# A change to a kernel

A Trainium2 kernel in raw Bass. Each change is traced through the code before it is run; then its result is given, and at the end why.

## The inputs

From the reference program:

~~~python
D_MODEL = 1024
BATCH = 1
SEQ = 512
DEPTH = 2
N_MIXERS = 2
N_RWKV_LAYERS = (DEPTH + 1) // 2
N_ATTN_LAYERS = DEPTH // 2
RWKV_HEAD_SIZE = 64
RWKV_HEADS = D_MODEL // RWKV_HEAD_SIZE
RWKV_DECAY_LORA = max(32, int(round(1.8 * D_MODEL ** 0.5 / 32)) * 32)
RWKV_AAA_LORA = max(32, int(round(1.8 * D_MODEL ** 0.5 / 32)) * 32)
RWKV_MV_LORA = max(32, int(round(1.3 * D_MODEL ** 0.5 / 32)) * 32)
RWKV_GATE_LORA = max(32, int(round(0.6 * D_MODEL ** 0.8 / 32)) * 32)
RWKV_LN_EPS = 64e-5
ATTN_HEAD_DIM = 64
ATTN_HEADS = D_MODEL // ATTN_HEAD_DIM
DILATION_PAIRS = ((128, 1), (512, 4), (2048, 16))
N_GROUPS = len(DILATION_PAIRS)
BAND_BLOCK = max(w // d for w, d in DILATION_PAIRS)
NUM_BUCKETS = 32
MAX_DISTANCE = max(w for w, _ in DILATION_PAIRS)
NEG_INF = -1e30
D_FF = -(-8 * D_MODEL // (3 * 256)) * 256
RMS_EPS = 1e-6
kernel_name = "hybrid_rwkv7_dilated_attn_trunk"
~~~

The reference program's inputs, by name, type and shape:

~~~text
x: float32 [1, 512, 1024]
mix_norm: float32 [2, 1024]
ffn_norm: float32 [2, 1024]
ffn_w_in: float32 [2, 1024, 5632]
ffn_w_out: float32 [2, 2816, 1024]
rwkv_mu: float32 [1, 6, 1024]
rwkv_w_rkv: float32 [1, 3, 1024, 1024]
rwkv_w0: float32 [1, 1024]
rwkv_w1: float32 [1, 1024, 64]
rwkv_w2: float32 [1, 64, 1024]
rwkv_a0: float32 [1, 1024]
rwkv_a1: float32 [1, 1024, 64]
rwkv_a2: float32 [1, 64, 1024]
rwkv_v0: float32 [0, 1024]
rwkv_v1: float32 [0, 1024, 32]
rwkv_v2: float32 [0, 32, 1024]
rwkv_g1: float32 [1, 1024, 160]
rwkv_g2: float32 [1, 160, 1024]
rwkv_k_k: float32 [1, 1024]
rwkv_k_a: float32 [1, 1024]
rwkv_r_k: float32 [1, 1024]
rwkv_ln_w: float32 [1, 1024]
rwkv_ln_b: float32 [1, 1024]
rwkv_w_o: float32 [1, 1024, 1024]
attn_w_qkv: float32 [1, 1024, 9216]
attn_q_gain: float32 [1, 3, 64]
attn_k_gain: float32 [1, 3, 64]
attn_w_o: float32 [1, 1024, 1024]
rel_bias: float32 [32, 48]
~~~

## The kernel

This version passes the check below. Parts that the changes do not touch are left out, as marked.

~~~python
import math
from contextlib import ExitStack
import numpy as np
import concourse.bass as bass
from concourse import mybir
F32 = mybir.dt.float32
F32R = mybir.dt.float32r
ALU = mybir.AluOpType
ACT = mybir.ActivationFunctionType
P = 128
S = 512
D = 1024
KC = D // P
HD = 64
NHP = D // P
NT = S // P
# ... lines 17 to 34 left out
PAN_WO1 = PAN_QKV + 9 * NHP
# ... lines 36 to 41 left out
N_LEV = 6
# ... lines 43 to 46 left out
def shape_constants():
# ... lines 48 to 52 left out
    c[:, C_HEAD:C_HEAD + P] = same(HD)
    c[:, C_MEAN:C_MEAN + P] = same(HD) / float(HD)
# ... lines 55 to 57 left out
    for e in range(2):
        flipped = (col % 2 == 1) & (row == col - 1)
        plain = (row % 2 == 1) & (col == row - 1)
        c[:, C_FIRST + e * CH:C_FIRST + (e + 1) * CH] = -1.0 * np.where((i // CH == e)[:, None], flipped, plain)
# ... lines 62 to 97 left out
O_X = O_RSTD + S
O_A = O_X + KC * S
O_B = O_A + 2 * KC * S
TOTAL = 53120
# ... lines 102 to 113 left out
assert O_E + 384 <= TOTAL
# ... lines 115 to 148 left out
assert O_YC + S <= TOTAL and O_NT0 >= O_B + 2 * KC * S
O_NT1 = O_A
O_FT = O_A + 6 * S
O_XG = O_B
O_HD = O_XG + 2 * KC * S
assert O_HD + 2 * FC * S <= TOTAL
O_QR = O_A + 6 * S
O_QS = O_QR + 2 * S
O_QQ = O_QS + S
O_VR = O_QQ + S
O_BIAS = O_VR + S
O_OA = O_BIAS + 2 * S
O_DF = O_OA + S
O_DW = O_DF + S
assert O_DW + S <= O_B
O_O = O_HD
# ... lines 165 to 173 stand in the diff
    with ExitStack() as ctx:
        def windows(dtype, name, cuts):
            seen = []
            for at, end in zip(cuts, cuts[1:]):
                with ExitStack() as placed:
                    if at:
                        placed.enter_context(nc.sbuf_tensor(f"before_{name}{at}", [P, at], dtype))
                    seen.append((at, end, placed.enter_context(nc.sbuf_tensor(f"{name}{at}", [P, end - at], dtype))))
            return seen
        def window(seen, off, n, lo, hi):
            for at, end, tensor in seen:
                if at <= off < end:
                    return tensor[lo:hi, off - at:off - at + n]
        as_f32, as_f32r = windows(F32, "f", F_CUTS), windows(F32R, "r", R_CUTS)
        ctx.enter_context(nc.sbuf_tensor("whole_map", [P, TOTAL], F32))
        banks = [ctx.enter_context(nc.psum_tensor(f"bank{i}", [P, 512], F32)) for i in range(8)]
# ... lines 190 to 196 left out
        def f(off, n=S, lo=0, hi=P):
            return window(as_f32, off, n, lo, hi)
        def r(off, n=S, lo=0, hi=P):
            return window(as_f32r, off, n, lo, hi)
        def rf(off, n=S, lo=0, hi=P):
            return r(off, n, lo, hi).bitcast(F32)
        def con(c, n=P, lo=0, hi=P):
            return f(O_CON + c, n, lo, hi)
        def vec(name, k, lo=0, hi=P):
            return f(O_PV + VECS.index(name) * KC + k, 1, lo, hi)
        def kol(c, lo=0, hi=P):
            return f(O_PV + c, 1, lo, hi)
# ... lines 209 to 215 left out
        MIX_HI = [O_XM, O_A + KC * S, O_XM + 2 * KC * S, O_XM, O_XM + 2 * KC * S, O_XX]
# ... lines 217 to 229 left out
        T_WO1 = T_QKV + 9 * NHP
# ... lines 231 to 241 left out
        assert len(PANEL_AT) == N_PAN
        def each_iteration(uses):
            return [(name, k + ahead) for k in range(-1, NHP + 1) for name, ahead in uses
                    if 0 <= k + ahead < NHP]
        SIDE = {0: [("w", 1), ("kk", 1), ("b_tr", 0), ("bonus", 1), ("akv", 0), ("mean", -1), ("var", -1),
                    ("first", 1), ("bsc", 1), ("ksc", 1), ("g", -1)],
                1: [("a", 1), ("v_tr", 0), ("a_tr", 0), ("k_tr", 0), ("akv", 0), ("first", 1), ("bsc", 1), ("ksc", 1)]}
        SIDE_TURN = {b: {use: n for n, use in enumerate(each_iteration(SIDE[b]))} for b in SIDE}
        def side_read(eng, b, name, hp):
            eng.wait_ge(s[f"bank{b}_free"], SIDE_TURN[b][name, hp] + 1)
        def projected(eng):
            for b in range(2):
                eng.wait_ge(s[f"tile_free{b}"], PAN_WO0 // 2)
# ... lines 255 to 267 stand in the diff
            if name == "lse":
                return base(hp + 1) + (8 if hp < NHP - 1 else 1)
            if name == 8:
                return base(hp + 1)
            return base(hp) + (name + 1 + (name == 7) if hp else name)
        def att_read(eng, b, name, hp):
            eng.wait_ge(s[f"bank{b}_free"], att_turn(b, name, hp) + 1)
        NORM_ACC = [O_TMP + 2 * S] + [x + 5 * S for x in NORM_TMP]
        def p_of(t):
            if t < T_OUT0:
                return t
# ... lines 279 to 289 left out
        def _(sp):
            for k in range(KC):
                sp.dma_start(hk(k), xT[k * P:(k + 1) * P, :]).then_inc(s[f"x_in{k}"], 16)
                if k == 0:
                    sp.dma_start(f(O_CON, 512), const[:, 0:512]).then_inc(s["con_in"], 16)
                    sp.dma_start(f(O_PV, N_PV), pvec).then_inc(s["con_in"], 16)
            def panel(p):
                if p >= RAW:
                    sp.wait_ge(s["w_lo"], p - RAW + 1)
                sp.dma_start(f(O_RAW + p % RAW * 1024, 1024), stream[p]).then_inc(s[f"w_raw{p % RAW}"], 16)
            for p in range(PAN_WO0 + RAW):
                panel(p)
                if p == 1:
                    sp.dma_start(f(O_OH, 3 * 384, 0, 33), const[0:33, C_OH:C_OH + 3 * 384]).then_inc(s["oh_in"], 16)
                    sp.dma_start(f(O_REL, 48, 0, 33), rel33).then_inc(s["oh_in"], 16)
            full(sp, PAN_WO0 - 1)
            sp.dma_start(f(O_CM, N_CM), const[:, C_SCORE:C_OH]).then_inc(s["mask_in"], 16)
            def gate_weights(hp):
                if hp >= 2:
                    sp.wait_ge(s["a_ps"], hp - 1)
                sp.dma_start(f(O_LWA + hp % 2 * 2 * P, 2 * P).rearrange("p (l n) -> p l n", l=2),
                             lora_out[:, 0:2, hp * P:(hp + 1) * P]).then_inc(s[f"lwa_in{hp % 2}"], 16)
            def output_gate_weights(hp):
                if hp >= 2:
                    sp.wait_ge(s["g_ps"], hp - 1)
                sp.dma_start(f(O_LWG + hp % 2 * 2 * P, 2 * P).rearrange("p (l n) -> p l n", l=2),
# ... lines 316 to 320 left out
            sp.wait_ge(s["bias_dma"], 48)
            for g in range(3):
                rows = bias_rows[g * 16 * 384:(g + 1) * 16 * 384]
                copies = bias_copies[g * 16 * P * 384:(g + 1) * 16 * P * 384]
                sp.dma_start(copies.rearrange("(h i u) -> h i u", h=16, i=P),
                             bass.AP(tensor=rows.tensor, offset=g * 16 * 384, ap=[[384, 16], [0, P], [1, 384]]))\
                    .then_inc(s["bias_rep"], 16)
            gate_weights(2)
            for hp in range(2, NHP):
                if hp + 1 < NHP:
                    gate_weights(hp + 1)
                output_gate_weights(hp)
            side_read(sp, 0, "bonus", NHP - 1)
            sp.wait_ge(s["v_tr"], NHP)
            for k in range(KC):
                sp.dma_start(xk(k), xT[k * P:(k + 1) * P, :]).then_inc(s["x_again"], 16)
# ... lines 337 to 350 stand in the diff
                        sp.dma_start(f(O_BIAS + h * S + at, width), src).then_inc(s[f"bias_in{h}"], 16)
            out_k = out.rearrange("(k p) t -> k p t", p=P)
            for m in range(KC):
                sp.wait_ge(freed(T_OUT1 + m), (T_OUT1 + m) // 2 + 1)
                sp.dma_start(out_k[m], xk(m)).then_inc(s["out_done"], 16)
            sp.wait_ge(s["out_done"], 16 * KC)
        @block.tensor
        def _(pe):
            def mm(out, lhsT, rhs, start=True, stop=True):
                return nc.tensor.matmul(out, lhsT, rhs, start=start, stop=stop, skip_group_check=True)
            def flip(out, in_):
                return nc.tensor.transpose(out, in_, con(C_ID))
            def product(t, q0, rhs_hi, rhs_lo, chunks, gate=None, gate0=0):
# ... lines 364 to 366 left out
                for j in range(chunks):
# ... lines 368 to 374 left out
                    mm(bank[:, :], w_hi, rhs_hi(j), j == 0, False)
                    mm(bank[:, :], w_hi, rhs_lo(j), False, False)
                    last = mm(bank[:, :], w_lo, rhs_hi(j), False, j == chunks - 1)
                    if col == 7 or j == chunks - 1:
                        last.then_inc(s["dense"], 1)
            def norm_sum(n):
# ... lines 381 to 383 left out
                mm(NORM_SUM[:, :], con(C_ONES), f(NORM_ACC[n])).then_inc(s["norm_ps"], 1)
# ... lines 385 to 387 left out
            for j in range(6):
                first = t
                while t < MIX_END[j]:
                    product(t, 8 * t, lambda c, j=j: mix_hi(j, c), lambda c, j=j: mix_lo(j, c), KC,
                            "mix_lo" if t == first else None, KC * j)
                    t += 1
            pe.wait_ge(s["oh_in"], 32)
            for g in range(3):
                if g:
                    pe.wait_ge(s["bias_sb"], g)
                mm(banks[6][0:16, 0:384], f(O_REL + 16 * g, 16, 0, 33),
# ... lines 399 to 402 left out
            def half(off, e, n=CH):
                return f(off, n, CH * e, CH * (e + 1))
            def chunk(off, hp, width, q, e):
                return off + hp % 2 * 4 * width + q * width + e * CH
            def gates(hp):
# ... lines 408 to 410 left out
                mm(banks[0][:, :], f(lw, P, 0, LORA), f(O_TW, S, 0, LORA)).then_inc(s["w_ps"], 1)
                fill(1, "a", hp)
                mm(banks[1][:, :], f(lw + P, P, 0, LORA), f(O_TA, S, 0, LORA)).then_inc(s["a_ps"], 1)
            def key_norm_sum(hp):
                fill(0, "kk", hp)
                pe.wait_ge(s["kk_sq"], hp + 1)
                mm(banks[0][:, :], con(C_HEAD), f(O_Q1)).then_inc(s["kk_ps"], 1)
            def bonus_sum(hp):
                fill(0, "bonus", hp)
                pe.wait_ge(s["rk"], hp + 1)
                mm(banks[0][:, :], con(C_HEAD), f(O_Q1)).then_inc(s["bonus_ps"], 1)
            def value_flip(hp):
                fill(1, "v_tr", hp)
                for q in range(NT):
                    last = flip(banks[1][:, q * P:(q + 1) * P], f(O_X + hp * S + q * P, P))
                last.then_inc(s["v_tr"], 1)
            def removal_flip(hp):
                fill(1, "a_tr", hp)
                pe.wait_ge(s["ar_a"], hp + 1)
                for q in range(NT):
                    last = flip(banks[1][:, q * P:(q + 1) * P], f(chunk(O_AR, hp, 2 * P, q, 0), P))
                last.then_inc(s["a_tr"], 1)
            def b_flip(hp):
                fill(0, "b_tr", hp)
                pe.wait_ge(s["bt"], hp + 1)
                for q in range(NT):
                    last = flip(banks[0][:, q * P:(q + 1) * P], f(chunk(O_BT, hp, P, q, 0), P))
                last.then_inc(s["b_tr"], 1)
            def k_flip(hp):
                fill(1, "k_tr", hp)
                pe.wait_ge(s["kt"], hp + 1)
                for q in range(NT):
                    last = flip(banks[1][:, q * P:(q + 1) * P], f(chunk(O_KT, hp, P, q, 0), P))
                last.then_inc(s["k_tr"], 1)
            def first_inverse(hp):
                for h in range(2):
                    fill(h, "first", hp)
                pe.wait_ge(s["ar_a"], hp + 1)
                pe.wait_ge(s["bt"], hp + 1)
                for q in range(NT):
# ... lines 451 to 453 left out
                    for e in range(2):
                        for h in range(2):
                            mm(to(e, h, e), b(e, h), a(e, h))
                        for h in range(2):
                            last = mm(to(e, h, 1 - e), a(e, h), b(e, h))
                last.then_inc(s["first_ps"], 1)
            def b_scores(hp):
# ... lines 461 to 465 left out
                for q in range(NT):
# ... lines 467 to 469 left out
                    for e in range(2):
                        for h in range(2):
                            mm(to(1 - e, h, 0), b(e, h), ar(e, h, 0))
                        for h in range(2):
                            last = mm(to(e, h, 1), b(e, h), ar(e, h, 1))
                last.then_inc(s["bsc_ps"], 1)
            def k_scores(hp):
# ... lines 477 to 481 left out
                for q in range(NT):
                    for e in range(2):
                        for h in range(2):
                            last = mm(banks[h][CH * e:CH * (e + 1), q * P:(q + 1) * P],
# ... lines 486 to 488 left out
            def score(off, hp, h, q, part):
                return off + hp % 2 * 2 * S + h * S + q * P + part * CH
            def block64(off, h, q):
                return off + h * 4 * CH + q * CH
            def a_k_v(hp):
# ... lines 494 to 498 left out
                for q in range(NT):
                    for h in range(2):
                        for e in range(2):
                            last = mm(banks[e][CH * e:CH * (e + 1), (h * 4 + q) * CH:(h * 4 + q + 1) * CH],
                                      half(score(O_KU, hp, h, q, 0), e), half(O_VTOK + q * P + h * HD, e))
# ... lines 504 to 506 left out
            def off_diagonal(hp, n):
# ... lines 508 to 516 left out
                for q in range(NT):
                    for h in range(2):
                        for e in range(2):
                            last = mm(banks[2 + e][CH * e:CH * (e + 1), (h * 4 + q) * CH:(h * 4 + q + 1) * CH],
                                      half(score(O_BU, hp, h, q, 0), 1 - e), half(block64(tu(hp, e), h, q), 1 - e))
                last.then_inc(s["x_ps"], 1)
            def next_inverse(hp, n):
# ... lines 524 to 527 left out
                for q in range(NT):
                    for h in range(2):
# ... lines 530 to 532 left out
                        if n < N_LEV - 1:
                            for e in range(2):
                                mm(to(e, 1 - e), u(e), x(e))
                        for e in range(2):
                            last = mm(to(e, e), x(e), u(e))
                last.then_inc(s["u_ps"], 1)
            def solve(hp):
# ... lines 540 to 542 left out
                for q in range(NT):
                    for h in range(2):
                        for e in range(2):
                            last = mm(banks[2 + 2 * h + e][CH * e:CH * (e + 1), q * P:(q + 1) * P],
                                      half(block64(tu(hp, e), h, q), e), half(O_YY + h * S + q * P, e, P))
                last.then_inc(s["z_ps"], 1)
            def transitions(hp):
# ... lines 550 to 554 left out
                for q in range(NT):
                    token = lambda off, e, h: half(off + q * P + h * HD, e)
                    pq = lambda e, h, n: half(O_PQ + h * S + q * P + n * HD, e)
                    unit = lambda e: half(O_CON + C_ID + e * CH, e)
                    to = lambda e, h, n: banks[2 + e][HD * h:HD * (h + 1), q * P + n * HD:q * P + (n + 1) * HD]
                    for e, h in quarters:
                        mm(to(e, h, 0), pq(e, h, 0), token(O_BTOK, e, h), q == 0, False)
                    for e, h in quarters:
                        mm(to(e, h, 0), unit(e), unit(e), False, False)
                    for e, h in quarters:
                        mm(to(e, h, 1), token(O_BTOK, e, h), pq(e, h, 1), False, False)
                    for e, h in quarters:
                        last = mm(to(e, h, 1), token(O_KTOK, e, h), token(O_VTOK, e, h), False, True)
                last.then_inc(s["gh_ps"], 1)
            def readout(hp):
                quarters = [(e, h) for h in range(2) for e in range(2)]
                for q in range(NT):
                    pq = lambda e, h, n: half(O_PQ + h * S + q * P + n * HD, e)
                    to = lambda e, h, n: banks[4 + e][HD * h:HD * (h + 1), (n * 4 + q) * CH:(n * 4 + q + 1) * CH]
                    for e, h in quarters:
                        mm(to(e, h, 0), pq(e, h, 0), half(score(O_BU, hp, h, q, 1), e), q == 0, False)
                    for e, h in quarters:
                        mm(to(e, h, 1), pq(e, h, 1), half(score(O_BU, hp, h, q, 1), e), False, False)
                    for e, h in quarters:
                        last = mm(to(e, h, 1), half(O_VTOK + q * P + h * HD, e), half(score(O_KU, hp, h, q, 1), e),
                                  False, True)
                last.then_inc(s["ry_ps"], 1)
            def walk(hp, c):
# ... lines 583 to 592 left out
                if c < NCH - 1:
                    mm(banks[7][:, 0:P], f(O_GT + c * P, P), state).then_inc(s["s_ps"], 1)
                last = mm(banks[6][:, c * CH:(c + 1) * CH], state, f(O_R2 + c * CH, CH))
                if c == NCH - 1:
                    last.then_inc(s["y_ps"], 1)
            def mean(hp):
                fill(0, "mean", hp)
                pe.wait_ge(s["y_sb"], hp + 1)
                mm(banks[0][:, :], con(C_MEAN), f(O_Y)).then_inc(s["mean_ps"], 1)
            def variance(hp):
                fill(0, "var", hp)
                pe.wait_ge(s["y_sq"], hp + 1)
                mm(banks[0][:, :], con(C_MEAN), f(O_Y)).then_inc(s["var_ps"], 1)
            def output_gate(hp):
# ... lines 607 to 609 left out
                mm(banks[0][:, :], f(lw, P), f(O_TG), True, False)
                mm(banks[0][:, :], f(lw + P, P, 0, GLORA - P), f(O_TG + S, S, 0, GLORA - P),
                   False, True).then_inc(s["g_ps"], 1)
            projected(pe)
            for k in range(-1, NHP + 1):
                here, after, before = 0 <= k < NHP, k + 1 < NHP, k >= 1
# ... lines 616 to 677 left out
            for m in range(KC):
                product(T_WO0 + m, 8 * (PAN_WO0 + m), lambda c: r(O_A + c * S), lambda c: r(O_A + (KC + c) * S),
# ... lines 680 to 691 left out
            def qkv(hp, g, kind):
                return O_QN + (hp % 2 * 6 + g * 2 + kind) * S
            def fill_att(b, name, hp):
                if att_turn(b, name, hp):
                    pe.wait_ge(s[f"bank{b}_free"], att_turn(b, name, hp))
            def projection_aux(hp, i):
                g, kind = divmod(i, 3)
                fill_att(4, i, hp)
                if kind < 2:
                    pe.wait_ge(s["q_sq"], 6 * hp + 2 * g + kind + 1)
                    mm(banks[4][:, :], con(C_HEAD), f(O_QQ)).then_inc(s["aux_ps"], 1)
                else:
                    pe.wait_ge(freed(T_QKV + 9 * hp + i), (T_QKV + 9 * hp + i) // 2 + 1)
# ... lines 705 to 726 stand in the diff
            def flip_probs(hp, h, g):
                fill_att(5, (h, g), hp)
                pe.wait_ge(s[f"probs{h}"], 8 * hp + (4 if g < 2 else 8))
# ... lines 730 to 739 stand in the diff
                if g == 0:
                    att_read(pe, 4, 2, hp)
                for j, (kind, q, e) in enumerate(GROUPS[g]):
                    if kind == "A":
# ... lines 744 to 758 stand in the diff
                last.then_inc(s["lse_ps"], 1)
            for it in range(NHP + 1):
                a = it - 1
                for i in range(9):
                    if it < NHP:
# ... lines 764 to 788 stand in the diff
                        KC, "att_lo" if m == 0 else None)
            norm_sum(3)
            feed_forward(1, T_IN1, PAN_IN1, T_OUT1, PAN_OUT1, None)
        @block.scalar
        def _(act):
            A = nc.scalar.activation
            ahead = [0]
            def exp_ln_tables():
                nc.scalar.preload_act_table_set("natural_log_exp_and_others")
            def split_high(panel):
                while ahead[0] <= min(panel, N_PAN - 1):
# ... lines 800 to 832 left out
            OUT = {PAN_R + k: (O_A + k * S, ACT.Copy) for k in range(KC)}
            OUT.update({PAN_K + k: (O_A + (KC + k) * S, ACT.Copy) for k in range(KC)})
# ... lines 835 to 837 left out
            for t in range(PAN_WO0):
                split_high(t + LEAD)
                for i in MIXED_AT.get(t, []):
                    round_mixed(i)
                full(act, t)
                off, func = OUT[t]
                A(f(off), banks[t % 2][:, :], func).then_inc(freed(t), 1)
# ... lines 845 to 856 left out
            def half(off, e, n=S):
                return f(off, n, CH * e, CH * (e + 1))
            def key_squares(hp):
                if hp:
                    act.wait_ge(s["bonus_ps"], hp)
                A(f(O_Q1), f(O_A + (KC + hp) * S), ACT.Square, scale=vec("k_k", hp)).then_inc(s["kk_sq"], 1)
# ... lines 863 to 890 left out
            def keep_removal(hp):
                side(1, (s["a_tr"], hp + 1), bc(f(O_YY, 2 * S), (S, 2), (P, NT), (1, HD)),
                     in_=banks[1][:, :].rearrange("p (q h n) -> p h q n", q=NT, h=2), scale=-1.0)
# ... lines 894 to 897 left out
            def keep_a_k_v(hp):
                for e in range(2):
                    side(e, (s["akv_ps"], hp + 1),
                         bc(f(O_YY + HD, 2 * S - HD, CH * e, CH * (e + 1)), (S, 2), (P, NT), (1, HD)),
                         in_=banks[e][CH * e:CH * (e + 1), :].rearrange("p (h q n) -> p h q n", h=2, q=NT))
            def keep_inverse(hp, n):
                act.wait_ge(s["u_ps"], (N_LEV - 1) * hp + n)
                lo, hi = (0, P) if n < N_LEV - 1 else (0, CH)
                A(f(O_TU + hp % 2 * 2 * S, S, lo, hi), banks[4][lo:hi, :], ACT.Copy).then_inc(s["u0_sb"], 1)
# ... lines 907 to 910 left out
            def keep_transitions(hp):
# ... lines 912 to 914 left out
                for e in range(2):
                    if e:
                        act.wait_ge(s["h_sb"], 4 * hp + 2)
                    for h in range(2):
                        lo = HD * h
                        A(bc(f(O_GT + e * P + lo, NCH * P - e * P - lo, lo, lo + HD), (2 * P, NT), (1, HD)),
                          banks[2 + e][lo:lo + HD, :].rearrange("p (q j) -> p q j", q=NT)[:, :, 0:HD], ACT.Copy)\
                            .then_inc(s["g_sb"], 1)
            def keep_readout(hp):
                act.wait_ge(s["ry_ps"], hp + 1)
                for e in (1, 0):
                    if e == 0:
                        act.wait_ge(s["r2_sb"], 2 * hp + 1)
                    A(bc(f(O_Y + e * CH, S - e * CH), (P, NT), (1, CH)),
                      banks[4 + e][:, 4 * CH:8 * CH].rearrange("p (q i) -> p q i", q=NT), ACT.Copy)\
# ... lines 930 to 939 left out
            def output_high(hp):
                side_read(act, 0, "g", hp)
                A(r(O_A + hp * S), f(O_YC), ACT.Copy).then_inc(s["yo_hi"], 1)
            projected(act)
            for it in range(2):
                act.wait_ge(s["zeroed"], it + 1)
            for k in range(-1, NHP + 1):
                here, after, before = 0 <= k < NHP, k + 1 < NHP, k >= 1
# ... lines 948 to 1005 left out
            def squares(hp, i):
                g, kind = divmod(i, 3)
                if kind < 2:
# ... lines 1009 to 1012 left out
                    A(f(O_QQ), f(O_QR + n % 2 * S), ACT.Square).then_inc(s["q_sq"], 1)
            def projection_aux(hp, i):
                g, kind = divmod(i, 3)
                act.wait_ge(s["aux_ps"], 9 * hp + i + 1)
                if kind < 2:
# ... lines 1018 to 1020 left out
                    free(A(f(O_QS), banks[4][:, :], ACT.Ln, bias=kol(K_EPS), scale=1.0 / HD), 4)
                    att_read(act, 4, i, hp)
                    A(f(O_QS), f(O_QS), ACT.Exp, scale=-0.5).then_inc(s["q_rs"], 1)
                else:
                    free(A(f(O_VT + (hp % 2 * 3 + g) * S), banks[4][:, :], ACT.Copy), 4)
            def exps(hp, h, half):
                sm = O_SM + 40 * h
                act.wait_ge(s[f"neg_max{h}"], 2 * hp + half + 1)
                for n in range(4 * half, 4 * half + 4):
                    first = P if n == 0 else 0
                    tile = f(O_P + h * 4 * S + n * 2 * P + first, 2 * P - first)
                    A(tile, tile, ACT.Exp, bias=f(sm + 8 + n, 1), accum_out=f(sm + 16 + n, 1))\
                        .then_inc(s[f"exp{h}"], 1)
                if hp:
                    act.wait_ge(s["lse_ps"], hp)
# ... lines 1036 to 1045 stand in the diff
                att_read(act, 7, None, hp)
                A(r(O_O + hp * S), f(O_DF), ACT.Copy).then_inc(s["att_hi"], 1)
            exp_ln_tables()
            for it in range(NHP + 1):
                a = it - 1
# ... lines 1051 to 1056 stand in the diff
                    if a < 0:
                        continue
                    if i == 0:
# ... lines 1060 to 1078 stand in the diff
            combine(NHP - 1)
            residual(2, T_WO1)
            feed_forward(1, T_IN1, T_OUT1)
            for m in range(KC):
                split_high(p_of(T_OUT1 + m) + LEAD)
        @block.vector
        def _(dve):
            V = nc.vector
            TT, STT, TS = V.tensor_tensor, V.scalar_tensor_tensor, V.tensor_scalar
            ahead = [0]
            def split_low(panel):
# ... lines 1090 to 1095 left out
            def add_squares(i, sq, acc, first):
                dve.wait_ge(s["sq"], i + 1)
                if first:
# ... lines 1099 to 1121 left out
            def differences(first, last):
                for k in range(first, last):
# ... lines 1124 to 1134 left out
            for t in range(PAN_WO0):
# ... lines 1136 to 1144 left out
                for i in MIXED_AT.get(t, []):
                    mix(i)
                for i in MIXED_AT.get(t, []):
# ... lines 1148 to 1150 left out
            def half(off, e, n=S):
                return f(off, n, CH * e, CH * (e + 1))
# ... lines 1153 to 1161 left out
            def unit_key(hp):
# ... lines 1163 to 1165 left out
                STT(f(O_KK), f(O_A + (KC + hp) * S), vec("k_k", hp), f(O_RN), ALU.mult, ALU.mult).then_inc(s["kk"], 1)
            def bonus_terms(hp):
                dve.wait_ge(s["kp"], hp + 1)
                dve.wait_ge(s["kk_ps"], hp + 1)
                STT(f(O_Q1), f(O_A + hp * S), vec("r_k", hp), f(O_KS), ALU.mult, ALU.mult).then_inc(s["rk"], 1)
# ... lines 1171 to 1182 left out
            def score_masks(hp, name, off):
                dve.wait_ge(s[f"{name}_ps"], hp + 1)
                for h in range(2):
                    free(TT(bc(f(off + hp % 2 * 2 * S + h * S), (P, NT), (1, P)),
                            banks[h][:, :].rearrange("p (q i) -> p q i", q=NT),
                            bc(f(O_CM, P), (0, NT), (1, P)), ALU.mult), h)
            def first_masks(hp):
                dve.wait_ge(s["first_ps"], hp + 1)
                for h in range(2):
                    free(TT(bc(f(O_TU + hp % 2 * 2 * S + h * 4 * CH, S + 4 * CH), (S, 2), (CH, NT), (1, CH)),
                            banks[h][:, :].rearrange("p (e q i) -> p e q i", e=2, q=NT),
                            bc(f(O_CM + C_FIRST - C_SCORE, P), (CH, 2), (0, NT), (1, CH)), ALU.mult), h)
# ... lines 1195 to 1201 left out
            def keep_inverse(hp, n):
                dve.wait_ge(s["u_ps"], (N_LEV - 1) * hp + n)
                lo, hi = (0, P) if n < N_LEV - 1 else (CH, P)
                V.tensor_copy(f(O_TU + hp % 2 * 2 * S + S, S, lo, hi), banks[5][lo:hi, :]).then_inc(s["u1_sb"], 1)
# ... lines 1206 to 1209 left out
            def transitions(hp):
                dve.wait_ge(s["gh_ps"], hp + 1)
                for e in (1, 0):
                    n = NT - e
                    if e == 0:
                        dve.wait_ge(s["g_sb"], 4 * hp + 2)
                    for h in range(2):
                        lo = HD * h
                        ps = banks[2 + e][lo:lo + HD, :].rearrange("p (q j) -> p q j", q=NT)
                        TT(bc(f(O_HB + e * P + lo, NCH * P - e * P - lo, lo, lo + HD), (2 * P, n), (1, HD)),
                           ps[:, 0:n, HD:P],
                           bc(f(scale_at(hp) + e, 8 - e, lo, lo + HD), (2, n), (0, HD)), ALU.mult)\
                            .then_inc(s["h_sb"], 1)
            def readout(hp):
                dve.wait_ge(s["ry_ps"], hp + 1)
                for e in range(2):
# ... lines 1226 to 1228 left out
                    TT(bc(f(O_R2 + e * CH, S - e * CH), (P, NT), (1, CH)),
                       banks[4 + e][:, 0:4 * CH].rearrange("p (q i) -> p q i", q=NT),
                       bc(ar, (2 * P, NT), (1, CH)), ALU.add).then_inc(s["r2_sb"], 1)
# ... lines 1232 to 1254 left out
            for k in range(-1, NHP + 1):
                here, after, before = 0 <= k < NHP, k + 1 < NHP, k >= 1
# ... lines 1257 to 1364 left out
            def take_projection(hp, i):
# ... lines 1366 to 1368 left out
                if kind < 2:
# ... lines 1370 to 1372 left out
                    out, in0, in1 = f(O_QR + n % 2 * S), banks[t % 2][:, :], f(O_RSTD)
# ... lines 1374 to 1377 left out
                    if g:
                        out = by_residue(O_VR)
                        in0 = in0.rearrange("p (i r) -> p i r", r=4)
                        in1 = in1.rearrange("p (i r) -> p i r", r=4)
                TT(out, in0, in1, ALU.mult).then_inc(freed(t), 1)
            def by_residue(off):
                return bc(f(off), (1, P), (P, 4))
            def norm_projection(hp, i):
                g, kind = divmod(i, 3)
                if kind < 2:
# ... lines 1388 to 1394 stand in the diff
                        STT(by_residue(to), bc(f(O_QR + n % 2 * S), (4, P), (1, 4)), gain,
                            bc(f(O_QS), (4, P), (1, 4)), ALU.mult, ALU.mult).then_inc(s["qk_norm"], 1)
                    else:
# ... lines 1398 to 1408 stand in the diff
                    w = 2 * P - first
                    ins = V.tensor_tensor_reduce(
                        out=f(O_P + h * 4 * S + n * 2 * P + first, w), in0=banks[b][:, e * 2 * P + first:(e + 1) * 2 * P],
                        in1=f(O_BIAS + h * S + (0 if pair < 2 else 2 * P) + first, w), scale=1.0, scalar=-3.0e38,
                        op0=ALU.add, op1=ALU.max, accum_out=f(O_SM + 40 * h + n, 1))
# ... lines 1414 to 1427 stand in the diff
                else:
                    TT(f(sm + 32, 4), f(sm, 4), f(sm + 32, 4), ALU.add).then_inc(s[f"lse{h}"], 1)
                dve.wait_ge(s["inv_sum"], inv)
                for n in range(4):
                    first = P if n == half == 0 else 0
                    tile = f(O_P + h * 4 * S + (4 * half + n) * 2 * P + first, 2 * P - first)
                    TS(tile, tile, f(sm + 24 + n, 1), None, ALU.mult).then_inc(s[f"probs{h}"], 1)
# ... lines 1435 to 1441 stand in the diff
                att_read(dve, 4, "lse", hp)
                TT(f(O_DF), f(O_DF), f(O_DW), ALU.mult).then_inc(s["o_step"], 1)
                dve.wait_ge(s["o_step"], 2 * hp + 2)
                att_free(TT(pr(O_DF), pr(O_DF), ob, ALU.add), 7)
            def combine_low(hp):
                dve.wait_ge(s["att_hi"], hp + 1)
                TT(r(O_O + (KC + hp) * S), f(O_DF), rf(O_O + hp * S), ALU.subtract).then_inc(s["att_lo"], 1)
            TS(f(O_SM + 90, 3), f(O_PV + len(VECS) * KC, 3), HD ** -0.5, None, ALU.mult).then_inc(s["q_gain"], 1)
            dve.wait_ge(s["q_gain"], 1)
            dve.wait_ge(s["rstd"], 3)
            for it in range(NHP + 1):
                a = it - 1
                for i in range(9):
                    if it < NHP:
                        split_low(p_of(T_QKV + 9 * it + i) + LEAD)
                        take_projection(it, i)
                        if i:
                            norm_projection(it, i - 1)
                    if a < 0:
                        continue
# ... lines 1462 to 1474 stand in the diff
            feed_forward(1, T_IN1, T_OUT1)
            for m in range(KC):
                split_low(p_of(T_OUT1 + m) + LEAD)
                t = T_OUT1 + m
                full(dve, t)
                TT(xk(m), banks[t % 2][:, :], xk(m), ALU.add).then_inc(freed(t), 1)
        @block.gpsimd
        def _(pool):
            TT, TS = nc.gpsimd.tensor_tensor, nc.gpsimd.tensor_scalar
            STT = nc.gpsimd.scalar_tensor_tensor
# ... lines 1485 to 1493 left out
            def ar(hp, n):
                return bc(f(O_AR + hp % 2 * 2 * S + n * P, 2 * S - n * P), (2 * P, NT), (CH, 2), (1, CH))
            def ep(n):
                return bc(f(O_EP + n, NCH * (CH + 1) - n), (2 * (CH + 1), NT), (CH + 1, 2), (1, CH))
            def by_chunk(off):
                return bc(f(off), (P, NT), (CH, 2), (1, CH))
            def by_eight(off):
                return bc(f(off), (CH, NCH), (1, CH))
            def gate_key(hp):
# ... lines 1503 to 1507 left out
                TT(f(O_KS), f(O_KS), f(O_A + (KC + hp) * S), ALU.mult).then_inc(s["kp"], 1)
# ... lines 1509 to 1514 left out
            def scaled_receptance(hp):
# ... lines 1516 to 1518 left out
                TT(ar(hp, 1), by_chunk(O_A + hp * S), ep(1), ALU.mult).then_inc(s["ar_r"], 1)
# ... lines 1520 to 1532 left out
            def first_units(hp):
                for b in range(2):
                    side_read(pool, b, "first", hp)
# ... lines 1536 to 1552 left out
            def output_low(hp):
                pool.wait_ge(s["yo_hi"], hp + 1)
                TT(r(O_A + (KC + hp) * S), f(O_YC), rf(O_A + hp * S), ALU.subtract).then_inc(s["yo_lo"], 1)
            for k in range(-1, NHP + 1):
                after, before = k + 1 < NHP, k >= 1
# ... lines 1558 to 1570 left out
def kernel(**inputs):
# ... lines 1572 to 1582 left out
    qkv = a["attn_w_qkv"][0].reshape(D, 9, NHP, P).transpose(0, 2, 1, 3).reshape(D, 9 * D)
    g1 = padded(a["rwkv_g1"][0], D, 2 * P)
    parts = [a["rwkv_w_rkv"][0, 0], padded(a["rwkv_w1"][0], D, P), a["rwkv_w_rkv"][0, 1],
             a["rwkv_w_rkv"][0, 2], padded(a["rwkv_a1"][0], D, P), g1, a["rwkv_w_o"][0], w_in[0],
             a["ffn_w_out"][0], qkv, a["attn_w_o"][0], w_in[1], a["ffn_w_out"][1]]
# ... lines 1588 to 1613 left out
~~~

## The check

Each version is built for the chip and then run in the instruction-level simulator with its race detector on. The run must end, and the outputs must be finite and agree with the reference within bounds. A version can fail by a data race, a semaphore race, a deadlock, NaN or inf, wrong values, a read of memory that it has not written, or a refusal by the build. The simulator fills memory that was never written with NaN and refuses most reads of bytes that still belong to an earlier tile.

## Change 1, to the kernel above

~~~diff
--- before.py
+++ after.py
@@ -165,9 +165,9 @@
 O_QN = O_O + 2 * KC * S
 O_VT = O_QN + 12 * S
 O_P = O_VT + 6 * S
-O_PT = O_P + 8 * S
-N_PT = 3
-assert O_PT + N_PT * S <= TOTAL
+O_PT = O_A
+N_PT = 4
+assert O_P + 8 * S <= TOTAL and O_PT + N_PT * S <= O_QR
 F_CUTS = (0, O_A, O_C1, O_EP, O_VTOK, TOTAL)
 R_CUTS = (0, O_A, O_C1, O_HD + 4 * S, O_HD + 37 * S, TOTAL)
 def trunk(nc, xT, stream, lora_out, pvec, const, rel33, out):
@@ -255,13 +255,15 @@
         GROUPS = [[("A", 0, 1), ("A", 1, 0), ("A", 1, 1), ("A", 2, 0)], [("A", 2, 1), ("A", 3, 0), ("A", 3, 1)],
                   [("B", 0, 0), ("B", 0, 1), ("B", 1, 0), ("B", 1, 1)],
                   [("B", 2, 0), ("B", 2, 1), ("B", 3, 0), ("B", 3, 1)]]
+        def flip_turn(hp, h, g):
+            return 8 * hp + 2 * g + h
         def att_turn(b, name, hp):
             return att_step(b, name, hp)
         def att_step(b, name, hp):
             if b in (2, 3):
-                return 4 * hp + 2 * name[0] + name[1] // 2
+                return 4 * hp + name[1]
             if b == 5:
-                return 8 * hp + 4 * name[0] + name[1]
+                return flip_turn(hp, *name)
             if b in (6, 7):
                 return hp
             base = lambda it: 8 + 10 * (it - 1) if it else 0
@@ -337,14 +339,14 @@
             for p in range(PAN_WO0 + RAW, N_PAN):
                 panel(p)
                 hp, i = divmod(p - PAN_QKV, 9)
-                if 0 <= hp < NHP and i in (5, 8):
-                    h = 0 if i == 5 else 1
+                if 0 <= hp < NHP and i in (7, 8):
+                    h = i - 7
                     if hp == 0 and h == 0:
                         sp.wait_ge(s["bias_rep"], 48)
                         sp.wait_ge(s["hd_lo"], FC)
                         full(sp, T_QKV - 1)
                     if hp:
-                        att_read(sp, 3, (h, 3), hp - 1)
+                        att_read(sp, 2 + h, (h, 3), hp - 1)
                     for g, at, width in ((0, 0, 2 * P), (1, 2 * P, P), (2, 3 * P, P)):
                         src = bass.AP(tensor=bias_copies.tensor, offset=(g * 16 + 2 * hp + h) * P * 384 + P - 1,
                                       ap=[[383, P], [1, width]])
@@ -705,22 +707,25 @@
                     for q in range(NT):
                         last = flip(banks[4][:, q * P:(q + 1) * P], f(O_VR + q * P, P))
                     last.then_inc(s["aux_ps"], 1)
-            def logits(hp, h, pair):
-                lo, b = HD * h, 2 + pair % 2
-                fill_att(b, (h, pair), hp)
+            def logits(hp, pair):
+                for h in range(2):
+                    fill_att(2 + h, (h, pair), hp)
                 pe.wait_ge(s["qk_norm"], 6 * hp + (2 if pair < 2 else 6))
+                head = lambda off, n, h: f(off, n, HD * h, HD * (h + 1))
                 for e in range(2):
                     n = pair % 2 * 2 + e
-                    o = banks[b][:, e * 2 * P:(e + 1) * 2 * P]
-                    if pair < 2:
-                        first = P if n == 0 else 0
-                        last = mm(o[:, first:2 * P], f(qkv(hp, 0, 0) + n * P, P, lo, lo + HD),
-                                  f(qkv(hp, 0, 1) + (n - 1) * P + first, 2 * P - first, lo, lo + HD))
-                    else:
-                        for g in (1, 2):
-                            last = mm(o[:, (g - 1) * P:g * P], f(qkv(hp, g, 0) + n * P, P, lo, lo + HD),
-                                      f(qkv(hp, g, 1) + n * P, P, lo, lo + HD))
-                last.then_inc(s[f"logits{b}"], 1)
+                    for g in ((0,) if pair < 2 else (1, 2)):
+                        first = P if pair < 2 and n == 0 else 0
+                        for h in range(2):
+                            o = banks[2 + h][:, e * 2 * P:(e + 1) * 2 * P]
+                            if g == 0:
+                                last = mm(o[:, first:2 * P], head(qkv(hp, 0, 0) + n * P, P, h),
+                                          head(qkv(hp, 0, 1) + (n - 1) * P + first, 2 * P - first, h))
+                            else:
+                                last = mm(o[:, (g - 1) * P:g * P], head(qkv(hp, g, 0) + n * P, P, h),
+                                          head(qkv(hp, g, 1) + n * P, P, h))
+                            if e == 1 and g in (0, 2):
+                                last.then_inc(s[f"logits{h}"], 1)
             def block_of(h, what):
                 kind, n, e = what
                 return O_P + h * 4 * S + (n + (4 if kind == "B" else 0)) * 2 * P + e * P
@@ -730,10 +735,10 @@
                 for j, what in enumerate(GROUPS[g]):
                     last = flip(banks[5][:, j * P:(j + 1) * P], f(block_of(h, what), P))
                 last.then_inc(s["flipped"], 1)
-            def attend(hp, h, g):
-                lo, n = HD * h, 8 * hp + 4 * h + g
-                att_read(pe, 5, (h, g), hp)
-                if h == 0 and g in (0, 2):
+            def attend(hp, g):
+                for h in range(2):
+                    att_read(pe, 5, (h, g), hp)
+                if g in (0, 2):
                     fill_att(6 if g == 0 else 7, None, hp)
                 if g == 2:
                     att_read(pe, 4, 8, hp)
@@ -744,15 +749,18 @@
                         b, v = 6, O_VT + hp % 2 * 3 * S + (q - 1 + e) * P
                     else:
                         b, v = 7, O_VT + (hp % 2 * 3 + 1 + e) * S + q * P
-                    last = mm(banks[b][lo:lo + HD, q * P:(q + 1) * P], f(v + lo, HD),
-                              f(O_PT + n % N_PT * S + j * P, P), g in (0, 2) and j == 0, False)
+                    for h in range(2):
+                        lo, n = HD * h, flip_turn(hp, h, g)
+                        last = mm(banks[b][lo:lo + HD, q * P:(q + 1) * P], f(v + lo, HD),
+                                  f(O_PT + n % N_PT * S + j * P, P), g in (0, 2) and j == 0, False)
                 last.then_inc(s["attended"], 1)
             def lse_difference(hp):
                 fill_att(4, "lse", hp)
                 for h in range(2):
                     pe.wait_ge(s[f"lse{h}"], 2 * (hp + 1))
-                    lo = HD * h
-                    for n in range(2 * NT):
+                for n in range(2 * NT):
+                    for h in range(2):
+                        lo = HD * h
                         o = banks[4][lo:lo + HD, n * P:(n + 1) * P] if n < NT else \
                             banks[4][lo:lo + HD, n - NT:S:4]
                         last = mm(o, bc(f(O_SM + 40 * h + 32 + n, 1), (0, HD)), con(C_ID), n == 0, False)
@@ -764,25 +772,22 @@
                         t = T_QKV + 9 * it + i
                         product(t, 8 * (PAN_QKV + 9 * it + i), lambda c: r(O_XG + c * S),
                                 lambda c: r(O_XG + (KC + c) * S), KC, "xg_lo" if it == i == 0 else None, KC)
+                    if a >= 0 and 3 <= i <= 6:
+                        flip_probs(a, 0, i - 3)
                     if i and it < NHP:
                         projection_aux(it, i - 1)
                     if a < 0:
                         continue
                     if i == 0:
                         projection_aux(a, 8)
+                    if 3 <= i <= 6:
+                        flip_probs(a, 1, i - 3)
                     if i < 4:
-                        logits(a, i // 2, i % 2 * 2)
-                        logits(a, i // 2, i % 2 * 2 + 1)
-                    for h, g in {3: [(0, 0)], 4: [(0, 1)], 5: [(0, 2)], 6: [(0, 3), (1, 0)], 7: [(1, 1)],
-                                 8: [(1, 2)]}.get(i, []):
-                        attend(a, h, g)
+                        logits(a, i)
+                    if 4 <= i <= 7:
+                        attend(a, i - 4)
                     if i == 7:
                         lse_difference(a)
-                    for h, g in {2: [(0, 0)], 3: [(0, 1)], 4: [(0, 2)], 5: [(0, 3), (1, 0)], 6: [(1, 1)],
-                                 7: [(1, 2)], 8: [(1, 3)]}.get(i, []):
-                        flip_probs(a, h, g)
-                    if i == 8:
-                        attend(a, 1, 3)
             att_read(pe, 7, None, NHP - 1)
             for m in range(KC):
                 product(T_WO1 + m, 8 * (PAN_WO1 + m), lambda c: r(O_O + c * S), lambda c: r(O_O + (KC + c) * S),
@@ -1036,10 +1041,10 @@
                 act.wait_ge(s[f"exp{h}"], 8 * hp + 4 * half + 4)
                 A(f(sm + 32 + 4 * half, 4), f(sm + 16 + 4 * half, 4), ACT.Ln).then_inc(s[f"log{h}"], 1)
             def keep_flipped(hp, h, g):
-                n = 8 * hp + 4 * h + g
+                n = flip_turn(hp, h, g)
                 act.wait_ge(s["flipped"], n + 1)
                 if n >= N_PT:
-                    act.wait_ge(s["attended"], n - N_PT + 1)
+                    act.wait_ge(s["attended"], (n - N_PT) // 2 + 1)
                 w = len(GROUPS[g]) * P
                 free(A(f(O_PT + n % N_PT * S, w), banks[5][:, 0:w], ACT.Copy), 5)
             def combine(hp):
@@ -1051,6 +1056,10 @@
                 for i in range(9):
                     if it < NHP:
                         split_high(p_of(T_QKV + 9 * it + i) + LEAD)
+                    if a >= 0 and 3 <= i <= 6:
+                        keep_flipped(a, 0, i - 3)
+                        keep_flipped(a, 1, i - 3)
+                    if it < NHP:
                         if i:
                             projection_aux(it, i - 1)
                         squares(it, i)
@@ -1060,19 +1069,17 @@
                         projection_aux(a, 8)
                         if a:
                             combine(a - 1)
-                    if 1 <= i <= 4:
-                        exps(a, (i - 1) // 2, (i - 1) % 2)
-                    for h, g in {2: [(0, 0)], 3: [(0, 1)], 4: [(0, 2)], 5: [(0, 3), (1, 0)], 6: [(1, 1)],
-                                 7: [(1, 2)], 8: [(1, 3)]}.get(i, []):
-                        keep_flipped(a, h, g)
+                    if i in (2, 4):
+                        for h in range(2):
+                            exps(a, h, i // 2 - 1)
                     if i == 7:
                         act.wait_ge(s["lse_ps"], a + 1)
                         if a:
                             act.wait_ge(s["att_lo"], a)
                         free(A(f(O_DW), banks[4][:, :], ACT.Sigmoid), 4)
                         exp_ln_tables()
-                    if i == 8:
-                        act.wait_ge(s["attended"], 8 * a + 6)
+                    if i == 6:
+                        act.wait_ge(s["attended"], 4 * a + 2)
                         if a:
                             act.wait_ge(s["att_lo"], a)
                         free(A(f(O_OA), banks[6][:, :], ACT.Copy), 6)
@@ -1388,7 +1395,7 @@
                     n = 6 * hp + 2 * g + kind
                     dve.wait_ge(s["q_rs"], n + 1)
                     if hp >= 2 and g == 0:
-                        dve.wait_ge(s["attended"], 8 * (hp - 1))
+                        dve.wait_ge(s["attended"], 4 * (hp - 1))
                     to = O_QN + (hp % 2 * 6 + g * 2 + kind) * S
                     gain = f(O_SM + 90 + g, 1) if kind == 0 else kol(len(VECS) * KC + 3 + g)
                     if g:
@@ -1398,11 +1405,11 @@
                         STT(f(to), f(O_QR + n % 2 * S), gain, f(O_QS), ALU.mult, ALU.mult)\
                             .then_inc(s["qk_norm"], 1)
             def biased(hp, h, pair):
-                b = 2 + pair % 2
-                dve.wait_ge(s[f"logits{b}"], 4 * hp + 2 * h + pair // 2 + 1)
+                b = 2 + h
+                dve.wait_ge(s[f"logits{h}"], 4 * hp + pair + 1)
                 dve.wait_ge(s[f"bias_in{h}"], 48 * (hp + 1))
                 if hp:
-                    dve.wait_ge(s["flipped"], 8 * (hp - 1) + 4 * h + 4)
+                    dve.wait_ge(s["flipped"], 8 * (hp - 1) + (4 if pair < 2 else 8))
                 for e in range(2):
                     n = 2 * pair + e
                     first = P if n == 0 else 0
@@ -1414,14 +1421,13 @@
                 att_free(ins, b)
             def negate_max(hp, h, half):
                 sm = O_SM + 40 * h + 4 * half
-                att_read(dve, 3, (h, 2 * half + 1), hp)
-                att_read(dve, 2, (h, 2 * half), hp)
+                att_read(dve, 2 + h, (h, 2 * half + 1), hp)
                 TS(f(sm + 8, 4), f(sm, 4), -1.0, None, ALU.mult).then_inc(s[f"neg_max{h}"], 1)
             def normalize(hp, h, half):
                 sm = O_SM + 40 * h + 4 * half
                 dve.wait_ge(s[f"exp{h}"], 8 * hp + 4 * half + 4)
                 V.reciprocal(f(sm + 24, 4), f(sm + 16, 4)).then_inc(s["inv_sum"], 1)
-                inv = 4 * hp + 2 * h + half + 1
+                inv = 4 * hp + 2 * half + h + 1
                 dve.wait_ge(s[f"log{h}"], 2 * hp + half + 1)
                 if half:
                     TT(f(sm + 32, 4), f(sm + 8, 4), f(sm + 32, 4), ALU.subtract).then_inc(s[f"lse{h}"], 1)
@@ -1435,7 +1441,7 @@
             def combine(hp):
                 ob = banks[7][:, :].rearrange("p (r i) -> p i r", r=4)
                 pr = lambda off: bc(f(off), (4, P), (1, 4))
-                dve.wait_ge(s["attended"], 8 * (hp + 1))
+                dve.wait_ge(s["attended"], 4 * (hp + 1))
                 att_read(dve, 6, None, hp)
                 TT(pr(O_DF), pr(O_OA), ob, ALU.subtract).then_inc(s["o_step"], 1)
                 dve.wait_ge(s["o_step"], 2 * hp + 1)
@@ -1462,13 +1468,16 @@
                     if i == 0 and a:
                         combine(a - 1)
                     if i < 4:
-                        biased(a, i // 2, i % 2 * 2)
-                        biased(a, i // 2, i % 2 * 2 + 1)
-                        negate_max(a, i // 2, i % 2)
+                        for h in range(2):
+                            biased(a, h, i)
+                        if i % 2:
+                            for h in range(2):
+                                negate_max(a, h, i // 2)
                     if i == 0 and a:
                         combine_low(a - 1)
-                    if 1 <= i <= 4:
-                        normalize(a, (i - 1) // 2, (i - 1) % 2)
+                    if i in (2, 4):
+                        for h in range(2):
+                            normalize(a, h, i // 2 - 1)
             combine(NHP - 1)
             combine_low(NHP - 1)
             residual(2, T_WO1)
~~~

### Trace

1. The hunks, in order.
- Layout: `O_PT = O_A`, `N_PT = 4`, new asserts.
- Turns: new `flip_turn` = 8hp+2g+h for bank 5; banks 2 and 3 become one per head, turn `4 * hp + name[1]`.
- SP: bias loads move from panels i=5, 8 to i=7, 8 and wait on `bank{2+h}_free`.
- PE `logits`: both heads interleaved into banks 2 and 3, with semaphores `logits0` and `logits1`.
- PE `attend(hp, g)`: both heads, one `attended` increment (4 per hp). `lse_difference` is interleaved. The loop is rescheduled.
- ACT: `keep_flipped` waits rescaled and moved ahead of `projection_aux`; `exps` at i=2, 4; the `O_OA` copy at i=6.
- DVE: `attended` scaled by 4, `biased`, `negate_max`, `inv` and the loop.

2. Space. `O_QR = O_A + 6 * S`; four slots of S end at O_A+4S, below it. QR, QS, QQ, VR, BIAS, OA, DF and DW occupy +6S to +16S, so nothing printed in attention overlaps +0 to +4S. Could a slot straddle a window cut? Slots are S-wide at multiples of S from O_A, and `r(O_A + c * S)` uses the same grid with the same `O_A, O_C1` cuts, so each slot fits one window.

3. Earlier and later owners of those bytes. The output-projection operands at O_A are read by PE in the T_WO0 products. `O_NT1 = O_A` is norm scratch. The first `keep_flipped` runs at it=1, i=3, after `flipped`, which follows `probs`, which DVE makes after `dve.wait_ge(s["rstd"], 3)`. Later norm scratch follows T_WO1 products, issued on PE after every attend; matmuls complete in program order, as the Trainium skill's TensorE page states. No overlap in time is visible.

4. Bank 5 turns. PE emits, for i=3..6, `flip_probs(a, 0, i - 3)` then `flip_probs(a, 1, i - 3)`: turns 8hp+0,1,2,...,7. ACT copies in the same order. `flipped` and `bank5_free` both advance 8 per hp, and `attend` waits for both heads' copies, the second at 8hp+2g+2.

5. Does the `O_PT` ring release correctly? Slot n%4 last held n-4, consumed by attend number (n-4)//2. Take hp=1, n=8: slot 0 held n=4 (hp=0, g=2, h=0); the wait is attended ≥ 3, the count after g=2. For n=11: n=7, wait 4. For hp=0, n=4: wait 1, attend g=0, which read n=0 and 1. The last, n=63: n=59, wait 30, attend 29. All match.

6. Banks 2 and 3. Turn 4hp+pair; PE fills after `bank{2+h}_free` ≥ 4hp+pair, and each `biased` frees once. For hp=0 the turns are 0,1,2,3; for hp=7, 28..31. Increment condition `e == 1 and g in (0, 2)`: pair<2 fires at g=0, pair≥2 at g=2, once per head. DVE waits 4hp+pair+1.

7. Could interleaved heads collide in PSUM? Heads sit on rows 0-63 and 64-127, different row tiles, which the Trainium skill's PSUM page forbids in one bank at once. Here `banks[2 + h]` gives each row tile its own bank. In `attend` the contraction is 128 rows and the heads differ in column tile: one bank, disjoint quadrants, which the same page allows.

8. Accumulation bits. In `attend`, start is set at g in (0,2), j=0, once for each head. Head 0 clears quadrants 0-1, head 1 quadrants 2-3, so neither clears the other. `lse_difference` has n=0 starts on separate quadrants likewise; the following n overwrite clear columns, then the strided ones add.

9. `O_P` reuse. `biased` for pair<2 waits flipped ≥ 8(hp-1)+4: groups 0 and 1 (A tiles) of both heads. Pair≥2 waits for all 8. The flips wait for `probs{h}` 8hp+4 or 8hp+8, and halves match A and B.

10. Statistics. `negate_max` dropped one wait, but the pairs of one head now share one bank, and `bank{2+h}_free` at 4hp+2half+2 covers both. `inv` = 4hp+2half+h+1 follows the call order half 0 (h0, h1), half 1 (h0, h1). `sm+32` is rewritten only after `lse_ps` ≥ hp.

11. Does `O_VT` lose protection with the later slot release? Slot 0 for hp is written at it=hp, i=3, after `keep_flipped(a,0,0)` with n=8(hp-1), attended ≥ 4(hp-1)-1: groups 0, 1 and 2 of hp-2. Slot 0 is read by groups 0 and 1 only. Slot 1 is written at i=6, after i=4's wait for 4(hp-1). `O_QN` waits attended ≥ 4(hp-1), every attend through hp-2.

12. Deadlock, i=3. PE: product, flip(0,0), aux(it,2), flip(1,0), logits(3). Flip(0,0) needs DVE normalize at i=2, which needs ACT exps at i=2, which need `neg_max` from DVE i=1, which needs logits(1). ACT at i=3 stands in `keep_flipped(a,1,0)` before its aux; does PE's aux(it,2) need anything behind that? It needs bank 4 freed by ACT's aux(it,1) at i=2 and DVE's i=2 projection: both earlier. Logits(3) needs pair 2 freed at DVE i=2, before normalize.

13. Middle and end. At i=4 PE's aux(it,3) needs `q_sq` from ACT i=3 and bank 4 from ACT i=3. At i=5 flip(0,2) needs normalize half 1 (DVE i=4), from exps at ACT i=4, after `keep_flipped(1,1)`, whose flip PE issued at i=4. At i=5 ACT needs attended 4hp+1 (PE i=4); at i=6, 4hp+2 (PE i=5). The `O_OA` copy at i=6 needs 4a+2 too, and `att_lo` a from i=0. Lse stays at i=7, between aux names 6 and 7, so bank 4's turns stand. At it=NHP the aux calls are skipped on PE and ACT alike.

14. SP. At panel (hp,7) it waits for `biased(hp-1,0,3)`, DVE i=3, which comes after splitting panel 3+LEAD: loaded if LEAD ≤ 4. The old wait at panel 5 was met at DVE i=1, again LEAD ≤ 4. The margin is identical; at panel 8 it is looser. Bias data is needed only at it=hp+1, so the later load still precedes its read.

15. Names. `logits0` and `logits1` are new, and the creation of `s` is among lines left out. Whether it makes names on demand cannot be told from the printed lines.

16. Weighing: counts, slots, bank ownership and cross-engine order all close. The riskiest new access is the `O_PT` write over O_A with four slots, whose reuse is closed by `act.wait_ge(s["attended"], (n - N_PT) // 2 + 1)`. The unseen semaphore list is the remaining doubt. The forecast is a pass.

Verdict before the run: it passes the check (chance of passing: 84 in 100).

### Result

The version passed the check. It also gave the right result on a Trainium2 chip.

## Why change 1 passed

A near version deadlocked:

~~~text
DeadlockException: Deadlock detected!
simulate(): machine quiescent with 20 timeline(s) still parked — deadlock:
  core 0 I-14520: parked on SemWait { wait: SyncWait { sync_type: semaphore, id: 189, ant_name: Some("flipped"), wait_mode: sem_ge_imm, wait_value: Some(2), wait_reg: None }, receive_overhead_ns: 8 }
  core 0 I-17527: parked on SemWait { wait: SyncWait { sync_type: semaphore, id: 237, ant_name: Some("inv_sum"), wait_mode: sem_ge_imm, wait_value: Some(3), wait_reg: None }, receive_overhead_ns: 7 }
[cut]
~~~

From that version to this one:

~~~diff
--- before.py
+++ after.py
@@ -1428,5 +1428,5 @@
                 dve.wait_ge(s[f"exp{h}"], 8 * hp + 4 * half + 4)
                 V.reciprocal(f(sm + 24, 4), f(sm + 16, 4)).then_inc(s["inv_sum"], 1)
-                inv = 4 * hp + 2 * h + half + 1
+                inv = 4 * hp + 2 * half + h + 1
                 dve.wait_ge(s[f"log{h}"], 2 * hp + half + 1)
                 if half:
~~~

The likeliest place to break is `normalize`. DVE makes `inv_sum` by `V.reciprocal(...).then_inc(s["inv_sum"], 1)` and then waits for its own count with `dve.wait_ge(s["inv_sum"], inv)`. The loop now calls half 0 for h=0 and h=1, then half 1 for h=0 and h=1. `inv = 4 * hp + 2 * half + h + 1` gives 1, 2, 3, 4 for hp=0, one per reciprocal in call order.

The near version kept `2 * h + half + 1`. Its second call (h=1, half=0) had made two increments but waited for 3, and the third is issued later on the same stalled engine. The message fits: I-17527 is parked on `inv_sum` at 3, likely that call. I-14520, parked on `flipped` at 2, is likely ACT in `keep_flipped(0, 1, 0)`, where n=1. That flip needs `probs1`, which the stuck `normalize` never makes.

The rule comes from the code: an engine cannot wait for a count that only its own later instruction completes. The near version on a chip: not run.

The new `O_PT` ring also holds: slot n%4 waits `(n - N_PT) // 2 + 1`, the attend that read n-4.

The trace in hindsight. Step 10 decided it: `inv` matches the call order, which is exactly where the near version stuck. Step 13 is false at "At it=NHP the aux calls are skipped": only `projection_aux(it, i - 1)` is skipped; at i=0 `projection_aux(a, 8)` still runs on both PE and ACT, so the pairing holds. Steps 4 to 6, 9, 11 and 14 recount correctly.

Step 16 named the `O_PT` write as riskiest; its count is right, but the near fault lay in `inv`. Step 15 rested on the left-out creation of `s`; the pass settles that `logits0` and `logits1` exist. Steps 2 and 3 leaned on unseen cut positions and norm scratch uses, and step 14 on an unseen `LEAD`; the pass raises no fault there.

To carry over. When a change swaps the nesting of calls that share one counting semaphore, recompute every wait value from the new call order, above all where the waiting engine also makes the increments.
